# A change to a kernel

A Trainium2 kernel in raw Bass. Each change is traced through the code before it is run; then its result is given, and at the end why.

## The inputs

From the reference program:

~~~python
D_MODEL = 1024
BATCH = 1
SEQ = 256
DEPTH = 2
CHUNK = 64
N_A = DEPTH // 2
N_B = DEPTH - N_A
HGRN_EXPAND = 128
HGRN_HEADS = D_MODEL // 128
HGRN_FDIM = HGRN_HEADS * HGRN_EXPAND
HGRN_VDIM = D_MODEL // HGRN_HEADS
DIFF_HEADS = D_MODEL // 128
DIFF_HEAD_DIM = D_MODEL // DIFF_HEADS // 2
Q_BLOCK = 128
REL_BUCKETS = 32
REL_MAX_DIST = 128
D_FF = 4 * D_MODEL
EPS = 1e-6
NEG_INF = -1e30
DEPTH_2 = 1
PLE_DIM = 256
MIX_WIDTH = D_MODEL
ATTN_WIDTH = MIX_WIDTH // 2
CONV_WIDTH = MIX_WIDTH - ATTN_WIDTH
V_DIM = 64
NOPE_DIM = 64
ROPE_DIM = 32
N_ATTN_HEADS = ATTN_WIDTH // V_DIM
Q_RANK = D_MODEL // 4
KV_RANK = D_MODEL // 4
N_CONV_GROUPS = 8
CONV_K = 3
IN_COLS = Q_RANK + KV_RANK + ROPE_DIM + 3 * CONV_WIDTH
D_FF_2 = ((8 * D_MODEL // 3 + 255) // 256) * 256
ROPE_THETA = 10000.0
_drawn_inputs = setup_inputs
def setup_inputs(seed=0):
    out = dict(first_inputs(seed))
    for name, value in second_inputs(seed + 1).items():
        if name != "x":
            out[name + "_2"] = value
    return out
def setup_inputs(seed=0):
    import zlib
    import numpy as np
    out = dict(_drawn_inputs(seed))
    spreads = {}
    factors = {'b_norm_pre': 3.206,
     'q_norm_2': 8.0,
     'kv_norm_2': 3.491,
     'attn_group_norm_2': 3.529,
     'conv_group_norm_2': 3.605,
     'ffn_post_norm_2': 3.006,
     'ple_norm_2': 4.9}
    for name, (base, spread) in spreads.items():
        noise = np.random.default_rng([zlib.crc32(name.encode()), seed]).standard_normal(out[name].shape)
        drawn = base * np.exp(spread * noise) if base else spread * noise
        out[name] = __import__('jax').numpy.asarray(drawn.astype(out[name].dtype))
    for name, factor in factors.items():
        out[name] = (out[name] * factor).astype(out[name].dtype)
    return out
~~~

## The kernel

This version passes the check below. Parts that the changes do not touch are left out, as marked.

~~~python
import math
from contextlib import ExitStack
import numpy as np
import concourse.bass as bass
from concourse import mybir
F32 = mybir.dt.float32
F32R = mybir.dt.float32r
I32 = mybir.dt.int32
U32 = mybir.dt.uint32
ALU = mybir.AluOpType
ACT = mybir.ActivationFunctionType
AX = mybir.AxisListType
P = 128
D = 1024
S = 256
KT = D // P
FF = 4 * D
FF2 = 2816
HEADS = 8
# ... lines 20 to 29 left out
LB_CLAMP = -80.0
T_IDENT = 0
# ... lines 32 to 53 left out
        same = (s // (2 * b)) == (q // (2 * b))
# ... lines 55 to 82 left out
STREAM = [("q", 1, 4), ("f", 1, 4), ("i", 1, 4), ("g", 1, 4), ("a_out", 1, 4), ("up0", 1, 16), ("down0", 4, 4),
          ("k", 1, 4), ("v", 1, 4), ("bq", 1, 4), ("b_out", 1, 4), ("up1", 1, 16), ("down1", 4, 4),
          ("in2", 1, 5), ("uq", 0, 4), ("ukv", 0, 6), ("cx", 1, 4), ("ple", 0, 4), ("out2", 1, 4), ("gu", 1, 22),
          ("down2", 3, 4), ("pg", 1, 4)]
TOKEN_MAJOR = {"i": 4, "v": 4, "ukv": 2}
UNIT0, PAIR0, COPY0 = {}, {}, {}
_u = _p = _c = 0
for _name, _per, _pairs in STREAM:
    UNIT0[_name], PAIR0[_name], COPY0[_name] = _u, _p, _c
# ... lines 92 to 97 left out
NORM_LIST = [("x", 4), ("gate", 4), ("a_post", 4), ("m0_pre", 4), ("m0_post", 4), ("kv_b", 4), ("sub", 4),
             ("b_post", 4), ("m1_pre", 4), ("m1_post", 4), ("mix_pre", 4), ("cq", 1), ("ckv", 1), ("conv", 2),
             ("att", 2), ("ple", 4), ("mix_post", 4), ("f_pre", 4), ("f_post", 4)]
NORM, SQ0 = {}, {}
_s = 0
for _n, (_name, _pairs) in enumerate(NORM_LIST):
# ... lines 104 to 109 stand in the diff
_s = _n = 0
for _name, _pairs in XS_LIST:
    XS0[_name], XN0[_name] = _s, _n
    _s += _pairs
# ... lines 114 to 116 left out
def layered_kernel(nc, a, out):
    ctx = ExitStack()
    with ctx:
# ... lines 120 to 132 left out
        xs = sb("xs", [P, KT, 2 * S], F32R)
        mo = sb("mo", [P, KT, S])
        sq = sb("sq", [P, KT, S])
# ... lines 136 to 139 left out
        rstd = sb("rstd", [P, S])
# ... lines 141 to 170 left out
        hg = over("hg", [P, HEADS, S], F32, 3 * K8)
        hv = over("hv", [P, 2, D], F32, 4 * K8)
# ... lines 173 to 203 left out
        ple = over("ple", [P, KT, S], F32, 10 * K8)
        rowbuf = over("rowbuf", [P, 2, D], F32, 0)
        ps = ctx.enter_context(nc.psum_tensor("ps", [P, 8, 512], F32))
        NS, B5, B6, B7 = 4, 5, 6, 7
        rel_dram = nc.dram_tensor("rel_rows", [16, REL], F32, kind="Internal").ap()
        def sem(name):
            return ctx.enter_context(nc.semaphore(name))
        raw_in = [sem(f"raw_in{i}") for i in range(SLOTS)]
        hi_ready = sem("hi_ready")
        lo_ready = sem("lo_ready")
        w_used = sem("w_used")
        small_ready = sem("small_ready")
        pair_copied = sem("pair_copied")
# ... lines 217 to 222 stand in the diff
        h_head = sem("h_head")
        h_ready = sem("h_ready")
        h_first = sem("h_first")
        xn_ready = sem("xn_ready")
# ... lines 227 to 235 left out
        rstd_ready = sem("rstd_ready")
        spread = sem("spread")
        rcol_turned = sem("rcol_turned")
# ... lines 239 to 251 left out
        f_sum, f_ln, f_dif, k_exp = sem("f_sum"), sem("f_ln"), sem("f_dif"), sem("k_exp")
# ... lines 253 to 256 left out
        f_raw, g_raw, g_silu = sem("f_raw"), sem("g_raw"), sem("g_silu")
# ... lines 258 to 261 left out
        aq_zero, aq_ready = sem("aq_zero"), sem("aq_ready")
# ... lines 263 to 278 left out
        ident = table[:, T_IDENT:T_IDENT + P]
# ... lines 280 to 383 left out
        def _(pe):
            mm = nc.tensor.matmul
            def quantum(s, kt0, nk, last_kt, x, kind, pset, kk0=0):
                hi, lo = w_hi[:, s, :].rearrange("p (k n) -> p k n", k=4), w_lo[:, s, :].rearrange("p (k n) -> p k n", k=4)
                for kk in range(kk0, kk0 + nk):
                    kt = kt0 + kk
                    first, last = kt == 0, kt == last_kt
                    for n in range(2):
                        bank = 2 * pset + n
                        if kind == "feat":
# ... lines 394 to 397 left out
                            else:
                                mm(ps[:, bank, 0:S], lo[:, kk, w], x[:, kt, 0:S], start=False, stop=False)
                                o = mm(ps[:, bank, :], hi[:, kk, w], x[:, kt, :], start=False, stop=last)
                        else:
                            xh = x[:, kt, n * P:(n + 1) * P]
                            xl = x[:, kt, S + n * P:S + (n + 1) * P]
                            mm(ps[:, bank, 0:S], xh, hi[:, kk, :], start=first, stop=False)
                            mm(ps[:, bank, 0:S], xh, lo[:, kk, :], start=False, stop=False)
                            o = mm(ps[:, bank, 0:S], xl, hi[:, kk, :], start=False, stop=last)
                return o
            def first_two(name, x, waits, mid=None):
                u, p = UNIT0[name], PAIR0[name]
                pe.wait_ge(pair_summed, p)
                for b, k2 in ((0, 0), (1, 0), (0, 1), (1, 1), (0, 2), (0, 3), (1, 2), (1, 3)):
                    part = k2 // 2
                    if b == 1 and k2 == 2 and mid is not None:
                        mid()
                    if k2 % 2 == 0:
                        pe.wait_ge(lo_ready, 2 * (u + b) + part + 1)
                    if b == 0:
                        waits(2 * k2, 2)
# ... lines 419 to 424 left out
            def stream(name, x, kinds=("feat",), per=1, pairs=4, body_pairs=2, peel=0, last_kt=KT - 1, waits=None,
                       mid=None, two=False):
                peel = max(peel, int(two))
                u0, p0 = UNIT0[name], PAIR0[name]
                if mid is not None:
                    peel = max(peel, 1)
                def body(i):
                    if two and isinstance(i, int) and i == 0:
                        first_two(name, x, waits, mid)
                        return
                    for b in range(body_pairs):
                        pr = i * body_pairs + b + p0
                        pset = (p0 + b) % 2
                        wait(pe, pair_summed, pr - 1)
                        for j in range(per):
                            du = b * per + j
                            for part in range(2):
                                u = u0 + du + i * (body_pairs * per)
                                s = slot_of(u0, du, part)
                                wait(pe, lo_ready, 2 * u + part + 1)
                                kt0 = 8 * j + 4 * part
                                nk = min(4, last_kt + 1 - kt0)
                                if waits is not None:
                                    waits(kt0, nk)
                                quantum(s, kt0, nk, last_kt, x, kinds[b % len(kinds)], pset).then_inc(w_used, 1)
                        if mid is not None and isinstance(i, int) and i == 0 and b == 0:
                            mid()
                times(pe, pairs // body_pairs, body, peel)
            def xs_wait(name):
                def w(kt0, nk):
                    pe.wait_ge(xs_ready, XS0[name] + (kt0 + nk) // 2)
# ... lines 456 to 471 stand in the diff
            for g in range(4):
                if g % 2 == 0:
                    pe.wait_ge(x_in[g // 2], 16)
                for t in range(2):
                    for m in range(2):
                        o = nc.tensor.transpose(ps[:, 4 + g, t * S + m * P:t * S + (m + 1) * P],
                                                xrow[:, m, (2 * g + t) * P:(2 * g + t + 1) * P], ident)
                o.then_inc(x_turned, 1)
                if g == 1:
                    pe.wait_ge(pre_in, 16)
                    nc.tensor.transpose(ps[:, 3, 0:KT], vrow_pre[:, :], ident[0:KT, 0:KT]).then_inc(pre_turned, 1)
# ... lines 483 to 492 stand in the diff
                    .then_inc(vec_turned, 1)
                pe.wait_ge(small_in, 32)
                pe.wait_ge(tab2_in, 16)
                mm(ps[0:16, B6, :], relb[:, :], table[0:32, T_BUCKET:T_BUCKET + REL], start=True, stop=True)\
# ... lines 497 to 502 stand in the diff
                    pe.wait_ge(lvl_mul, n)
                else:
                    pe.wait_ge(k_done, 4)
                    pe.wait_ge(q_silu, 4)
                m = lvl_m[:, n % 2, :].rearrange("p (h t) -> p h t", h=HEADS)
                for half in range(2):
                    for quad in range(2):
# ... lines 510 to 513 left out
                        for hh in range(4):
                            hd = 4 * quad + hh
                            tok = slice(half * P, (half + 1) * P)
                            lhs = (hk if n == 0 else m)[:, hd, tok]
                            rhs = (hq if n == 0 else m)[:, hd, tok]
                            o = mm(ps[:, NS + c % 4, hh * P:(hh + 1) * P], lhs, rhs, start=True, stop=True)
                        o.then_inc(lvl_scored, 1)
            def outer_level():
# ... lines 522 to 524 left out
                for quad in range(2):
                    c = 4 * n + quad
                    pe.wait_ge(lvl_taken, c - 3)
                    for hh in range(4):
                        hd = 4 * quad + hh
                        o = mm(ps[:, NS + c % 4, hh * P:(hh + 1) * P], m[:, hd, 0:P], m[:, hd, P:S],
                               start=True, stop=True)
                    o.then_inc(lvl_scored, 1)
            def one_pair(name, j, kind, x, waits=None):
                u, p = UNIT0[name] + j, PAIR0[name] + j
                wait(pe, pair_summed, p - 1)
                for part in range(2):
                    pe.wait_ge(lo_ready, 2 * u + part + 1)
                    if waits is not None:
                        waits(4 * part, 4)
                    quantum((2 * u + part) % SLOTS, 4 * part, 4, KT - 1, x, kind, p % 2).then_inc(w_used, 1)
            for j in range(4):
                one_pair("i", j, "tok", xs)
            for j in range(8):
                level(j)
                if j % 2 == 0:
                    one_pair("g", j // 2, "feat", xs)
# ... lines 547 to 549 left out
            def spread_heads(name):
                pe.wait_ge(rstd_ready, 2 if name == "gate" else 4)
                for j in range(4):
                    for t in range(2):
                        o = mm(ps[:, j, t * S:(t + 1) * S], row_pick[:, 2 * j + t, :], rstd2[:, :],
                               start=True, stop=True)
                    o.then_inc(spread, 1)
            for j in range(4):
                wait(pe, o_copied, j - 1)
                for t in range(2):
                    hd, at = 2 * j + t, t * S
                    v0 = hv[:, 0, hd * P:(hd + 1) * P]
                    v1 = hv[:, 1, hd * P:(hd + 1) * P]
                    bank = B5 + j % 2
                    mm(ps[:, bank, at:at + P], v0, acc0[:, hd, 0:P], start=True, stop=True)
                    mm(ps[:, bank, at + P:at + S], v0, acc0[:, hd, P:S], start=True, stop=False)
                    o = mm(ps[:, bank, at + P:at + S], v1, acc1[:, hd, :], start=False, stop=True)
                o.then_inc(o_ready, 1)
            sums("gate")
            pe.wait_ge(pair_summed, PAIR0["g"] + 4)
            pe.wait_ge(picks_ready, 1)
            spread_heads("gate")
            pe.wait_ge(xn_ready, XN0["hgrn"] + 4)
            stream("a_out", xs, waits=xs_wait("hgrn"), two=True)
            sums("a_post")
            stream("up0", xs, pairs=16, waits=xs_wait("m0"), mid=lambda: sums("m0_pre"), two=True)
            def us_wait(first):
                def w(kt0, nk):
                    pe.wait_ge(us_ready, first + (kt0 + nk) // 2)
# ... lines 579 to 591 stand in the diff
            pe.wait_ge(hankel_in, 16)
            pe.wait_ge(hankel_done, 2)
            def scores(c):
                hd, qt = c // 2, c % 2
                wait(pe, prob_ready, c - 3)
                keys = S if qt else P
                for m in range(2):
                    o_ap = ps[:, c % 4, m * S:m * S + keys]
                    mm(o_ap, table[:, T_FLIP:T_FLIP + P], hankel[:, 2 * hd + m, S - keys:S], start=True, stop=False)
                    o = mm(o_ap, aq[m][:, hd, qt * P:(qt + 1) * P], ak[:, hd, 0:keys], start=False, stop=True)
                o.then_inc(scores_ready, 1)
            def turn(c, banks):
# ... lines 604 to 606 left out
                for kt in range(qt + 1):
                    o = nc.tensor.transpose(ps[:, banks[c % len(banks)], kt * P:(kt + 1) * P],
                                            attn[:, c % 4, kt * P:(kt + 1) * P], ident)
                o.then_inc(attn_turned, 1)
            def values(hd, c, v):
                pe.wait_ge(attn_copied, c + 1)
                if c < 16:
                    pe.wait_ge(o_copied, 4 + hd // 2)
                elif hd > 1:
                    pe.wait_ge(lo_taken, hd // 2)
                at = (hd % 2) * S
                t = attn_t[:, hd % 2, :, :]
                mm(ps[:, B7, at:at + P], v[0], t[:, 0, 0:P], start=True, stop=True)
                mm(ps[:, B7, at + P:at + S], v[0], t[:, 0, P:S], start=True, stop=False)
                o = mm(ps[:, B7, at + P:at + S], v[1], t[:, 1, P:S], start=False, stop=True)
                if hd % 2:
# ... lines 623 to 625 left out
            def values1(hd):
                values(hd, 2 * hd + 1, [av[:, m, hd * P:(hd + 1) * P] for m in range(2)])
                if hd % 2 and hd > 1:
                    sum_pair("sub", hd // 2 - 1)
            for c in range(3):
                scores(c)
            pe.wait_ge(ms_ready, NORM["sub"])
# ... lines 633 to 639 left out
            sum_pair("sub", 3)
            spread_heads("sub")
            pe.wait_ge(xn_ready, XN0["attn"] + 4)
            stream("b_out", xs, waits=xs_wait("attn"), two=True)
            sums("b_post")
            stream("up1", xs, pairs=16, waits=xs_wait("m1"), mid=lambda: sums("m1_pre"), two=True)
            stream("down1", us, per=4, waits=us_wait(16), last_kt=FF // P - 1)
            sums("m1_post")
            first_two("in2", xs, xs_wait("mix"), lambda: sums("mix_pre"))
# ... lines 649 to 694 left out
            def scores2(c):
                hd, qt = c // 2, c % 2
# ... lines 697 to 722 left out
            short("ple", xs_s, 4, tiles, "p")
            def m_wait(kt0, nk):
                pe.wait_ge(xs_ready, XS0["att"] + (kt0 + nk) // 2)
            stream("out2", xs, waits=m_wait, mid=lambda: sums("ple"), two=True)
            sums("mix_post")
            stream("gu", xs, pairs=22, waits=xs_wait("f"), mid=lambda: sums("f_pre"), two=True)
            stream("down2", us, per=3, waits=us_wait(32), last_kt=FF2 // P - 1)
            sums("f_post")
            stream("pg", xs, waits=xs_wait("last"), two=True)
# ... lines 732 to 740 left out
        def _(act):
# ... lines 742 to 804 left out
            def squares(name, src, ready_sem, ready, pairs=None, rows_src=None):
                s0 = SQ0[name]
                for j in range(SQ_PAIRS[name] if pairs is None else pairs):
                    square(name, j, src[:, 2 * j:2 * j + 2, :], ready_sem, ready + j + 1)
            def square(name, j, src, ready_sem, ready):
                s0 = SQ0[name]
# ... lines 811 to 813 left out
                wait(act, sq_used, s0 + j - 3)
                fn(sq[:, 2 * k:2 * k + 2, :], src, ACT.Square).then_inc(sq_ready, 1)
# ... lines 816 to 828 left out
            def take_heads(c):
# ... lines 830 to 835 left out
                act.wait_ge(sq_used, SQ0[name] + j - 3)
                fn(sq[:, 2 * k:2 * k + 2, :], src, ACT.Square).then_inc(sq_ready, 1)
                act.wait_ge(sq_ready, SQ0[name] + j + 1)
# ... lines 839 to 842 left out
            def residual(name_post, name_pre, r, wcol):
                root(name_post)
                high_w(xs, wcol, r)
# ... lines 846 to 855 left out
            high_w(xs, V_A_PRE, None)
# ... lines 857 to 859 left out
            def one(name, j, copies=True, scale=1.0):
                u, p = UNIT0[name] + j, PAIR0[name] + j
                hi(u + 2, part=0)
                if copies:
                    copy_second(None, w_used, 2 * (u + 1), p % 2, p - 1, scale)
                hi(u + 2, part=1)
            root_tables()
            one("q", 0)
            root("x")
            silu_tables()
            for j in range(4):
                if j:
                    one("q", j)
# ... lines 873 to 883 left out
            ta, tb = lvl_d[:, 0, :].rearrange("p (h t) -> p h t", h=HEADS), lvl_d[:, 1, :].rearrange("p (h t) -> p h t", h=HEADS)
            def f_post(j):
                pr = slice(2 * j, 2 * j + 2)
                act.wait_ge(f_sum, j + 1)
                link(fn(ta[:, pr, :], hg[:, pr, :], ACT.Abs))
                link(fn(ta[:, pr, :], ta[:, pr, :], ACT.Exp, scale=-1.0))
                fn(ta[:, pr, :], ta[:, pr, :], ACT.Ln, bias=1.0)
                link(fn(tb[:, pr, :], tb[:, pr, :], ACT.Exp, scale=-1.0))
                for t in range(2):
                    o = fn(tb[:, 2 * j + t, :], tb[:, 2 * j + t, :], ACT.Ln, scale=small[:, 16 + 2 * j + t:17 + 2 * j + t],
                           bias=1.0)
                o.then_inc(f_ln, 1)
            def k_post(j):
# ... lines 897 to 907 stand in the diff
                if n < N_LEVELS and LEVELS[n - 1] < CHUNK:
                    v = d.rearrange("p (a s b) -> p a s b", s=2, b=LEVELS[n - 1])
                    fn(v[:, :, 0, :], v[:, :, 0, :], ACT.Exp, scale=-1.0)
# ... lines 911 to 920 stand in the diff
                if j % 2 == 0:
                    u, p = UNIT0["g"] + j // 2, PAIR0["g"] + j // 2
                    hi(u + 2, part=0)
                    if j + 3 <= N_LEVELS:
# ... lines 925 to 930 left out
            for j in range(4):
                act.wait_ge(g_raw, j + 1)
                fn(hg[:, 2 * j:2 * j + 2, :], hg[:, 2 * j:2 * j + 2, :], ACT.Silu).then_inc(g_silu, 1)
# ... lines 934 to 936 left out
            root("gate")
            for j in range(4):
                high("hgrn", j, mo, xs)
            def product_to_mo(name, post_name, copy_only=False):
                for j in range(4):
                    one(name, j)
                    square(post_name, j, mo[:, 2 * j:2 * j + 2, :], pair_summed, PAIR0[name] + j + 1)
            def deep_to_mo(name, per, post_name, folds=None):
                u0, p0 = UNIT0[name], PAIR0[name]
# ... lines 946 to 956 left out
            def up_post(first):
                def post(i, b):
                    act.wait_ge(u_ready, i + first + 1)
# ... lines 960 to 962 left out
            product_to_mo("a_out", "a_post")
            residual("a_post", "m0_pre", 0, V_M0_PRE)
            steps("up0", pairs=16, post=up_post(0), root_of="m0_pre")
            deep_to_mo("down0", 4, "m0_post", 0)
            residual("m0_post", "kv_b", 1, V_KV)
            one("k", 0)
            root("kv_b")
            high_w(xs_b, V_B_PRE, 1)
            for j in range(1, 4):
                one("k", j)
            for j in range(4):
                one("v", j, copies=False)
            for j in range(4):
                one("bq", j, scale=(D // HEADS // 2) ** -0.5)
# ... lines 977 to 984 left out
            def turned(c, banks):
                act.wait_ge(attn_turned, c + 1)
                hd, qt = c // 2, c % 2
                if hd % 8 >= 2:
                    n = (hd % 8) // 2
                    act.wait_ge(o_ready if hd % 2 else head_done, (4 * (1 + (c >= 16)) if hd % 2 else 4 * (c >= 16)) + n)
# ... lines 991 to 1063 left out
            for j in range(4):
# ... lines 1065 to 1067 left out
                fn(xs[:, 2 * j:2 * j + 2, 0:S], src[:, 2 * (j % 2):2 * (j % 2) + 2, :], ACT.Copy).then_inc(xs_hi, 1)
# ... lines 1069 to 1096 left out
            for j in range(4):
                wait_h(act, 5, j)
                fn(xs[:, 2 * j:2 * j + 2, 0:S], h[:, 2 * j:2 * j + 2, :], ACT.Copy).then_inc(xs_hi, 1)
# ... lines 1100 to 1107 left out
        def _(dve):
# ... lines 1109 to 1114 left out
            def lo(unit, reg=0, stepu=0, part=0):
                if isinstance(reg, int):
                    unit, reg, stepu = unit + reg * stepu, 0, 0
                if unit >= N_UNITS:
                    return
                g0 = 2 * unit + part
                s = g0 % SLOTS
                dve.wait_ge(hi_ready, g0 + 1 + reg * (2 * stepu))
                raw, hi, dst = w_raw[:, s, :], w_hi[:, s, :].bitcast(F32), w_lo[:, s, :]
                def sub(d, x, y):
                    return v.tensor_tensor(d, x, y, ALU.subtract)
                if unit == UNIT0["in2"] + 2 and stepu == 0:
                    r = raw[:, 0:4 * ROPE].rearrange("p (k n) -> p k n", k=4)
                    d = dst.rearrange("p (k c n) -> p k c n", k=4, c=8)
                    g = hi.rearrange("p (k c n) -> p k c n", k=4, c=8)
                    for c in range(3):
                        sub(d[:, :, c, :], r, g[:, :, c, :])
                    sub(d[:, :, 3, 0:16], r[:, :, 16:32], g[:, :, 3, 0:16])
                    sub(d[:, :, 3, 16:32], r[:, :, 0:16], g[:, :, 3, 16:32])
                    for c in range(4, 8):
                        o = sub(d[:, :, c, :], r, g[:, :, c, :])
                elif unit == UNIT0["uq"] and stepu == 0:
                    r = raw[:, 0:AH * QD].rearrange("p (h n) -> p h n", h=AH)
                    d = dst.rearrange("p (h n) -> p h n", h=AH)
                    g = hi.rearrange("p (h n) -> p h n", h=AH)
                    sub(d[:, :, 0:QD], r, g[:, :, 0:QD])
                    sub(d[:, :, QD:QD + 16], r[:, :, NOPE + 16:QD], g[:, :, QD:QD + 16])
                    o = sub(d[:, :, QD + 16:P], r[:, :, NOPE:NOPE + 16], g[:, :, QD + 16:P])
                elif unit == UNIT0["ukv"] and stepu == 0:
                    r = raw.rearrange("p (h n) -> p h n", h=AH)
                    n0 = AH * NOPE
                    sub(dst[:, 0:n0].rearrange("p (h n) -> p h n", h=AH), r[:, :, 0:NOPE],
                        hi[:, 0:n0].rearrange("p (h n) -> p h n", h=AH))
                    o = sub(dst[:, n0:].rearrange("p (h n) -> p h n", h=AH), r[:, :, NOPE:],
                            hi[:, n0:].rearrange("p (h n) -> p h n", h=AH))
                else:
                    o = sub(dst, raw, hi)
                o.then_inc(lo_ready, 1)
# ... lines 1153 to 1157 left out
            def one(name, j, dst, take=None):
                u, p = UNIT0[name] + j, PAIR0[name] + j
                lo(u + 2, part=0)
                dve.wait_ge(pair_copied, COPY0[name] + j + 1)
                if take is None:
                    total(p % 2, dst).then_inc(pair_summed, 1)
                else:
                    take(p % 2)
                lo(u + 2, part=1)
            def one_r(name, j, dst, done=None, pre=None, rows_=P, scale=None, low_late=False):
                u, p = UNIT0[name] + j, PAIR0[name] + j
                lo(u + 2, part=0)
                if pre is not None:
                    lo(u + 2, part=1)
                    pre()
                dve.wait_ge(pair_copied, COPY0[name] + j + 1)
                total(p % 2, dst, scale=scale).then_inc(pair_summed, 1)
                dve.wait_ge(pair_summed, p + 1)
                o = v.tensor_tensor(dst, dst, rstd2x(), ALU.mult)
                if done is not None:
                    o.then_inc(done, 1)
                if pre is None and not low_late:
                    lo(u + 2, part=1)
# ... lines 1181 to 1183 left out
            def one_tok(name, j, dst):
                u, p = UNIT0[name] + j, PAIR0[name] + j
                lo(u + 2, part=0)
                dve.wait_ge(w_used, 2 * (u + 1))
                for m in range(2):
                    o = v.tensor_scalar(dst[:, m, :], ps[:, 2 * (p % 2) + m, 0:S], rcol[:, m:m + 1], None, ALU.mult)
                o.then_inc(pair_summed, 1)
                lo(u + 2, part=1)
            def take_rcol(n):
                dve.wait_ge(rcol_turned, n)
                link(v.tensor_copy(rcol[:, :], ps[:, B7, 0:S:P]))
            def norm(name, width, dst=None, told=False):
                dst = rstd if dst is None else dst
                dve.wait_ge(sq_used, SQ0[name] + SQ_PAIRS[name])
                v.tensor_scalar(ms[:, :], ps[:, NS, 0:S], 1.0 / width, EPS, ALU.mult, ALU.add).then_inc(ms_ready, 1)
# ... lines 1199 to 1202 left out
                if told:
                    o.then_inc(rstd_ready, 1)
                    told_count[0] += 1
                    dve.wait_ge(rstd_ready, told_count[0])
# ... lines 1207 to 1209 left out
            def mlp_norm(name):
                norm(name, D)
                link(v.tensor_tensor(fold[:, :], rstd[:, :], rstd[:, :], ALU.mult))
            def weigh(dst, src, wcol, tile, r=None):
                r = rstd if r is None else r
# ... lines 1215 to 1229 left out
            def post(name, wcol, r, xname=None, wnext=None):
                norm(name, D)
                for j in range(4):
                    weigh(mo, mo, wcol, 2 * j)
                    o = weigh(mo, mo, wcol, 2 * j + 1)
                    if j == 0:
                        link(o)
                        v.tensor_tensor(h[:, 0:2, :], h[:, 0:2, :], mo[:, 0:2, :], ALU.add).then_inc(h_head, 1)
                    else:
                        o.then_inc(scaled, 1)
                    if j == 1 and xname is not None:
                        dve.wait_ge(h_head, r + 1)
                        low_w(xname, wnext, xs, 0)
                if xname is not None:
                    for j in range(1, 4):
                        dve.wait_ge(h_ready, 3 * r + j)
                        low_w(xname, wnext, xs, j)
# ... lines 1247 to 1255 left out
            lo(0, part=0)
            low_w("x", V_A_PRE, xs, 0)
            low_w("x", V_A_PRE, xs, 1)
            lo(0, part=1)
            low_w("x", V_A_PRE, xs, 2)
            low_w("x", V_A_PRE, xs, 3)
            lo(1, part=0)
# ... lines 1263 to 1269 stand in the diff
                dve.wait_ge(vec_ready, 1)
                lbv = vec[:, V_LB:V_LB + 8]
                v.tensor_tensor(small[:, 0:8], lbv, lbv, ALU.subtract).then_inc(lb_sub, 1)
                dve.wait_ge(rel_mul, 1)
# ... lines 1274 to 1278 left out
                v.tensor_reduce(lam_cols[:, 0:2], lam_prod[:, :].rearrange("p (a c) -> p a c", a=2), AX.X, ALU.add)\
                    .then_inc(lam_sum, 2)
            def small_work2():
# ... lines 1282 to 1285 left out
                v.tensor_scalar(small[:, 32:40], small[:, 16:24], -1.0, 1.0, ALU.mult, ALU.add).then_inc(lb_ready, 1)
# ... lines 1287 to 1289 left out
                link(v.tensor_scalar(lam_cols[:, 5:6], lam_cols[:, 4:5], -LAM_INIT, None, ALU.add))
                link(v.tensor_scalar(vec[:, V_SUBLN:V_SUBLN + 1], vec[:, V_SUBLN:V_SUBLN + 1], 1.0 - LAM_INIT, None,
                                     ALU.mult))
            def angles():
# ... lines 1294 to 1297 left out
                link(v.tensor_scalar(ang[:, 1, :], ang[:, 0, :], 1.0 / (2 * math.pi), MAGIC, ALU.mult, ALU.add))
# ... lines 1299 to 1302 left out
                for c in (c1, c2, c3):
                    link(v.scalar_tensor_tensor(ang[:, 0, :], ang[:, 1, :], -c, ang[:, 0, :], ALU.mult, ALU.add))
# ... lines 1305 to 1308 left out
                v.tensor_scalar(ang[:, 3, :], ang[:, 1, :], -1.0, math.pi / 2, ALU.mult, ALU.add).then_inc(ang_ready, 1)
            for j in range(4):
                one_r("q", j, hq[:, 2 * j:2 * j + 2, :], done=q_raw, pre=first_norm if j == 0 else None)
# ... lines 1312 to 1319 left out
            ta, tb = lvl_d[:, 0, :].rearrange("p (h t) -> p h t", h=HEADS), lvl_d[:, 1, :].rearrange("p (h t) -> p h t", h=HEADS)
            log_f = lvl_m[:, 0, :].rearrange("p (h t) -> p h t", h=HEADS)
            def f_mid(j):
                pr = slice(2 * j, 2 * j + 2)
                dve.wait_ge(f_ln, j + 1)
                link(v.scalar_tensor_tensor(log_f[:, pr, :], hg[:, pr, :], 0.0, ta[:, pr, :], ALU.min, ALU.subtract))
                v.tensor_tensor(hk[:, pr, :], log_f[:, pr, :], hg[:, pr, :], ALU.subtract).then_inc(f_dif, 1)
                link(v.tensor_tensor(log_f[:, pr, :], log_f[:, pr, :], tb[:, pr, :], ALU.add))
                v.tensor_tensor_scan(hb[:, pr, :].rearrange("p a b -> p (a b)"), table[:, T_SCAN:T_SCAN + 2 * S],
                                     log_f[:, pr, :].rearrange("p a b -> p (a b)"), 0.0, ALU.mult, ALU.add)
            def k_scale(j):
                dve.wait_ge(k_exp, j + 1)
                for t in range(2):
# ... lines 1333 to 1346 stand in the diff
                    dve.wait_ge(lvl_mul, n - 2)
                d = lvl_d[:, n % 2, :]
                if n < N_LEVELS and LEVELS[n - 1] < CHUNK:
                    b = LEVELS[n - 1]
                    x = bflat.rearrange("p (a s) -> p a s", s=2 * b)
                    o = v.tensor_tensor(d.rearrange("p (a s) -> p a s", s=2 * b), x,
                                        x[:, :, b - 1:b].broadcast_to([P, HEADS * S // (2 * b), 2 * b]), ALU.subtract)
                else:
                    x = bflat.rearrange("p (c s) -> p c s", s=CHUNK)
                    y = d.rearrange("p (c s) -> p c s", s=CHUNK)
                    if n < N_LEVELS:
                        o = v.tensor_copy(y[:, 1::2, :], x[:, 1::2, :])
                        o = v.tensor_tensor(y[:, 0::2, :], x[:, 0::2, CHUNK - 1:CHUNK]
                                            .broadcast_to([P, 2 * HEADS, CHUNK]), x[:, 0::2, :], ALU.subtract)
                    else:
                        v.tensor_copy(y[:, 2::4, :], x[:, 2::4, :])
                        v.tensor_tensor(y[:, 3::4, :], x[:, 2::4, CHUNK - 1:CHUNK]
                                        .broadcast_to([P, HEADS, CHUNK]), x[:, 3::4, :], ALU.add)
                        v.tensor_tensor(y[:, 1::4, :], x[:, 1::4, CHUNK - 1:CHUNK]
                                        .broadcast_to([P, HEADS, CHUNK]), x[:, 1::4, :], ALU.subtract)
                        link(v.tensor_tensor(y[:, 0::4, :], x[:, 0::4, CHUNK - 1:CHUNK]
                                             .broadcast_to([P, HEADS, CHUNK]), x[:, 0::4, :], ALU.subtract))
                        o = v.tensor_tensor(y[:, 0::4, :], x[:, 1::4, CHUNK - 1:CHUNK]
                                            .broadcast_to([P, HEADS, CHUNK]), y[:, 0::4, :], ALU.add)
                o.then_inc(lvl_dif, 1)
            def level_take(n):
                if n == N_LEVELS:
                    for quad in range(2):
                        c = 4 * n + quad
                        dve.wait_ge(lvl_scored, c + 1)
                        v.tensor_copy(acc0[:, 4 * quad:4 * quad + 4, P:S],
                                      ps[:, NS + c % 4, :].rearrange("p (h t) -> p h t", h=4)).then_inc(lvl_taken, 1)
# ... lines 1379 to 1381 left out
                for half in range(2):
                    for quad in range(2):
                        c = 4 * n + 2 * half + quad
                        dve.wait_ge(lvl_scored, c + 1)
# ... lines 1386 to 1399 stand in the diff
                if j % 2:
                    lo(UNIT0["g"] + j // 2 + 2, part=1)
                if j + 3 <= N_LEVELS:
                    level_dif(j + 3)
                if j % 2 == 0:
                    one_r("g", j // 2, hg[:, j:j + 2, :], done=g_raw, low_late=True)
            level_take(N_LEVELS)
            def head_norms(name, xname, wcol, told):
                norm(name, P, dst=rstd2, told=True)
                for j in range(4):
                    pr = slice(2 * j, 2 * j + 2)
                    dve.wait_ge(spread, told + j + 1)
                    if name == "gate":
# ... lines 1413 to 1416 left out
                    if j:
                        low(xname, j - 1, mo, xs)
                low(xname, 3, mo, xs)
            head_norms("gate", "hgrn", V_GATE, 0)
            def product_to_mo(name, per=1, folds=None):
                u0, p0, c0 = UNIT0[name], PAIR0[name], COPY0[name]
                for j in range(4):
                    for q in range(per):
                        u = u0 + j * per + q
                        lo(u + 2, part=0)
# ... lines 1427 to 1433 left out
                        lo(u + 2, part=1)
            def up(name, first, pre_name):
                u0, p0, c0 = UNIT0[name], PAIR0[name], COPY0[name]
                def body(i):
                    for b in range(2):
                        pset = (p0 + b) % 2
                        lo(u0 + b + 2, i, 2, 0)
# ... lines 1441 to 1446 left out
                        lo(u0 + b + 2, i, 2, 1)
                        dve.wait_ge(u_hi, first + b + 1 + i * 2)
# ... lines 1449 to 1455 left out
            product_to_mo("a_out")
            post("a_post", V_A_POST, 0, "m0", V_M0_PRE)
            up("up0", 0, "m0_pre")
            product_to_mo("down0", per=4, folds=0)
# ... lines 1460 to 1471 stand in the diff
            scale = (D // HEADS // 2) ** -0.5
            for j in range(4):
                def take(pset, j=j):
                    for m in range(2):
                        r = slice(64 * m, 64 * m + 64)
                        o = v.scalar_tensor_tensor(aq[m][r, 2 * j:2 * j + 2, :], ps[r, 2 * pset:2 * pset + 2, 0:S],
                                                   scale, tmp[r, pset, :, :], ALU.mult, ALU.add)
                    o.then_inc(pair_summed, 1)
                    dve.wait_ge(pair_summed, PAIR0["bq"] + j + 1)
                    for m in range(2):
                        r = slice(64 * m, 64 * m + 64)
                        q = aq[m][r, 2 * j:2 * j + 2, :]
                        o = v.tensor_tensor(q, q, rstd[r, :].rearrange("p (a t) -> p a t", a=1)
                                            .broadcast_to([64, 2, S]), ALU.mult)
                    o.then_inc(aq_ready, 1)
                one("bq", j, None, take)
# ... lines 1488 to 1498 left out
            def combine(c):
# ... lines 1500 to 1507 left out
                v.scalar_tensor_tensor(attn[:, c % 4, 0:keys], p0, srec[:, k, 0:1], p1, ALU.mult, ALU.add)\
# ... lines 1509 to 1515 left out
            head_norms("sub", "attn", V_SUBLN, 4)
            product_to_mo("b_out")
            post("b_post", V_B_POST, 2, "m1", V_M1_PRE)
            up("up1", 16, "m1_pre")
            product_to_mo("down1", per=4, folds=1)
            post("m1_post", V_M1_POST, 3, "mix", V_MIX_PRE)
            one_r("in2", 0, zc[:, 0:2, :], done=zc_ready, pre=lambda: norm("mix_pre", D))
            one_r("in2", 1, zc[:, 2:4, :], done=zc_ready)
            def take_kr(pset):
                v.tensor_tensor(zr[:, :], ps[:, 2 * pset, 0:S], tmp[:, pset, 0, :], ALU.add).then_inc(pair_summed, 1)
                dve.wait_ge(pair_summed, PAIR0["in2"] + 3)
                link(v.tensor_tensor(zr[:, :], zr[:, :], rstd[:, :], ALU.mult))
# ... lines 1528 to 1567 left out
            dve.wait_ge(w_used, 2 * (UNIT0["ukv"] + 1))
# ... lines 1569 to 1573 left out
            v.tensor_copy(pcol[:, :, :], ps[:, B7, :].rearrange("p (a b) -> p a b", a=2)).then_inc(xn_ready, 1)
# ... lines 1575 to 1659 left out
            def gu_body(i):
                for b in range(2):
                    pset = (p0 + b) % 2
                    first = isinstance(i, int) and i == 0 and b == 0
# ... lines 1664 to 1684 left out
            post("f_post", V_F_POST, 5)
            for j in range(4):
                wait_h(dve, 5, j)
                low("last", j, h, xs)
            for j in range(4):
                one("pg", j, mo[:, 2 * j:2 * j + 2, :])
# ... lines 1691 to 1694 left out
                link(v.tensor_tensor(mo[:, pr, :], mo[:, pr, :], ple[:, pr, :], ALU.mult))
                v.tensor_tensor(h[:, pr, :], h[:, pr, :], mo[:, pr, :], ALU.add).then_inc(pg_mul, 1)
# ... lines 1697 to 1700 left out
        def _(pool):
# ... lines 1702 to 1727 left out
            for n in range(1, N_LEVELS + 1):
                pool.wait_ge(lvl_exp, n)
                if n > 2:
                    pool.wait_ge(lvl_scored, 4 * (n - 1))
                b = LEVELS[n - 1] if n < N_LEVELS else P
                d, m = lvl_d[:, n % 2, :], lvl_m[:, n % 2, :]
# ... lines 1734 to 1739 stand in the diff
                    pr = slice(2 * j, 2 * j + 2)
                    g.tensor_tensor(h[:, pr, :], h[:, pr, :], mo[:, pr, :], ALU.add).then_inc(h_ready, 1)
            for j in range(4):
                pool.wait_ge(sq_ready, SQ0["gate"] + j + 1)
# ... lines 1744 to 1766 stand in the diff
        "mlp_norm_post", "mlp_w_up", "mlp_w_down", "p_2", "positions_2", "mix_pre_norm_2", "w_in_2", "q_norm_2",
        "kv_norm_2", "w_uq_2", "w_ukv_2", "conv_w_2", "attn_group_norm_2", "conv_group_norm_2", "w_out_2",
        "mix_post_norm_2", "ffn_pre_norm_2", "w_gate_2", "w_up_2", "w_down_2", "ffn_post_norm_2",
        "w_ple_proj_2", "ple_norm_2", "w_ple_gate_2"]
# ... lines 1771 to 1785 left out
~~~

## The check

Each version is built for the chip and then run in the instruction-level simulator with its race detector on. The run must end, and the outputs must be finite and agree with the reference within bounds. A version can fail by a data race, a semaphore race, a deadlock, NaN or inf, wrong values, a read of memory that it has not written, or a refusal by the build. The simulator fills memory that was never written with NaN and refuses most reads of bytes that still belong to an earlier tile.

## Change 1, to the kernel above

~~~diff
--- before.py
+++ after.py
@@ -104,6 +104,7 @@
     NORM[_name], SQ0[_name] = _n, _s
     _s += _pairs
 SQ_PAIRS = dict(NORM_LIST)
+PRE_ADDED = [x for x, pairs in NORM_LIST if pairs == 4 and x not in ("x", "gate", "sub")]
 XS_LIST = [("x", 4), ("hgrn", 4), ("m0", 4), ("kv", 4), ("b", 4), ("attn", 4), ("m1", 4), ("mix", 4),
            ("cq", 1), ("ckv", 1), ("p", 1), ("att", 2), ("conv", 2), ("f", 4), ("last", 4)]
 XS0, XN0 = {}, {}
@@ -217,6 +218,7 @@
         pair_summed = sem("pair_summed")
         sq_ready = sem("sq_ready")
         sq_used = sem("sq_used")
+        sq_added = sem("sq_added")
         ms_ready = sem("ms_ready")
         guess_ready = sem("guess_ready")
         scaled = sem("scaled")
@@ -456,16 +458,21 @@
                 return w
             def sum_pair(name, j):
                 s0, pairs = SQ0[name], SQ_PAIRS[name]
-                pe.wait_ge(sq_ready, s0 + j + 1)
+                added = name in PRE_ADDED
+                if added and j == 1:
+                    pe.wait_ge(sq_added, PRE_ADDED.index(name) + 1)
+                else:
+                    pe.wait_ge(sq_ready, s0 + j + 1)
                 k = (s0 + j) % 4
                 for t in range(2):
                     hd = 2 * j + t
                     by = table[:, T_PICK + P - hd:T_PICK + 2 * P - hd] if name in ("gate", "sub") else ones
-                    o = mm(ps[:, NS, 0:S], by, sq[:, 2 * k + t, :], start=(hd == 0), stop=(hd == 2 * pairs - 1))
-                o.then_inc(sq_used, 1)
+                    o = mm(ps[:, NS, 0:S], by, sq[:, 2 * k + t, :], start=(hd == (2 if added else 0)),
+                           stop=(hd == 2 * pairs - 1))
+                o.then_inc(sq_used, 2 if added and j == 1 else 1)
             def sums(name):
                 wait(pe, ms_ready, NORM[name])
-                for j in range(SQ_PAIRS[name]):
+                for j in range(int(name in PRE_ADDED), SQ_PAIRS[name]):
                     sum_pair(name, j)
             pe.wait_ge(tab_in, 16)
             xrow = mo[:, :, :].rearrange("p a b -> p (a b)").rearrange("p (m n) -> p m n", m=2)
@@ -483,10 +490,6 @@
             def setup_rest():
                 pe.wait_ge(h_first, 4)
                 sums("x")
-                pe.wait_ge(rstd_ready, 1)
-                for m in range(2):
-                    o = nc.tensor.transpose(ps[:, B7, m * P:(m + 1) * P], rstd[:, m * P:(m + 1) * P], ident)
-                o.then_inc(rcol_turned, 1)
                 pe.wait_ge(vec_in, 16 * N_DMA_VEC)
                 nc.tensor.transpose(ps[:, B5, 0:N_VEC], vrow[:, :], ident[0:N_VEC, 0:N_VEC])
                 nc.tensor.transpose(ps[:, B5, N_VEC:N_VEC + N_VEC2], vrow2[:, :], ident[0:N_VEC2, 0:N_VEC2])\
@@ -497,6 +500,12 @@
                     .then_inc(rel_mul, 1)
             pe.wait_ge(pre_ready, 1)
             stream("q", xs, pairs=8, waits=xs_wait("x"), mid=setup_rest, two=True)
+            def turn_rstd(told):
+                pe.wait_ge(rstd_ready, told)
+                for m in range(2):
+                    o = nc.tensor.transpose(ps[:, B7, m * P:(m + 1) * P], rstd[:, m * P:(m + 1) * P], ident)
+                o.then_inc(rcol_turned, 1)
+            turn_rstd(1)
             def level(n):
                 k_side = hk if n == 0 else None
                 if n > 0:
@@ -579,13 +588,8 @@
                 return w
             stream("down0", us, per=4, waits=us_wait(0), last_kt=FF // P - 1)
             sums("m0_post")
-            def kv_sums():
-                sums("kv_b")
-                pe.wait_ge(rstd_ready, 3)
-                for m in range(2):
-                    o = nc.tensor.transpose(ps[:, B7, m * P:(m + 1) * P], rstd[:, m * P:(m + 1) * P], ident)
-                o.then_inc(rcol_turned, 1)
-            stream("k", xs, waits=xs_wait("kv"), mid=kv_sums, two=True)
+            stream("k", xs, waits=xs_wait("kv"), mid=lambda: sums("kv_b"), two=True)
+            turn_rstd(3)
             stream("v", xs, kinds=("tok",))
             stream("bq", xs_b, waits=xs_wait("b"))
             pe.wait_ge(aq_ready, 4)
@@ -897,11 +901,6 @@
                 pr = slice(2 * j, 2 * j + 2)
                 act.wait_ge(f_dif, j + 1)
                 fn(hk[:, pr, :], hk[:, pr, :], ACT.Exp).then_inc(k_exp, 1)
-            for j in range(4):
-                one("f", j)
-                f_post(j)
-                if j:
-                    k_post(j - 1)
             def level_exp(n):
                 act.wait_ge(lvl_dif, n)
                 d = lvl_d[:, n % 2, :]
@@ -911,10 +910,15 @@
                     fn(v[:, :, 1, :], v[:, :, 1, :], ACT.Exp).then_inc(lvl_exp, 1)
                 else:
                     fn(d, d, ACT.Exp).then_inc(lvl_exp, 1)
-            for j in range(4):
-                one("i", j, copies=False)
-                if j == 0:
-                    k_post(3)
+            for j in range(8):
+                if j < 4:
+                    one("f", j)
+                else:
+                    one("i", j - 4, copies=False)
+                if 1 <= j <= 4:
+                    f_post(j - 1)
+                if 2 <= j <= 5:
+                    k_post(j - 2)
             level_exp(1)
             level_exp(2)
             for j in range(8):
@@ -1263,7 +1267,6 @@
             lo(1, part=1)
             def first_norm():
                 norm("x", D, told=True)
-                take_rcol(1)
             def small_work():
                 dve.wait_ge(vec_turned, 1)
                 v.tensor_copy(vec[:, 0:V_A_PRE], ps[:, B5, 0:V_A_PRE]).then_inc(vec_ready, 1)
@@ -1333,14 +1336,6 @@
                     o = v.tensor_scalar(hk[:, 2 * j + t, :], hk[:, 2 * j + t, :],
                                         small[:, 32 + 2 * j + t:33 + 2 * j + t], None, ALU.mult)
                 o.then_inc(k_done, 1)
-            for j in range(4):
-                one_r("f", j, hg[:, 2 * j:2 * j + 2, :], done=f_raw)
-                dve.wait_ge(f_raw, j + 1)
-                v.tensor_scalar(tb[:, 2 * j:2 * j + 2, :], hg[:, 2 * j:2 * j + 2, :], LB_CLAMP, None, ALU.max)\
-                    .then_inc(f_sum, 1)
-                if j:
-                    f_mid(j - 1)
-                    k_scale(j - 1)
             bflat = hb[:, :, :].rearrange("p h t -> p (h t)")
             def level_dif(n):
                 if n >= 3:
@@ -1386,14 +1381,25 @@
                         dst = acc1[:, 4 * quad:4 * quad + 4, :] if half else acc0[:, 4 * quad:4 * quad + 4, 0:P]
                         v.copy_predicated(dst, mask, ps[:, NS + c % 4, :].rearrange("p (h t) -> p h t", h=4))\
                             .then_inc(lvl_taken, 1)
-            for j in range(4):
-                one_tok("i", j, hv[:, :, S * j:S * (j + 1)])
-                if j == 0:
-                    f_mid(3)
-                    k_scale(3)
+            for j in range(8):
+                if j < 4:
+                    one_r("f", j, hg[:, 2 * j:2 * j + 2, :], done=f_raw, low_late=True)
+                    dve.wait_ge(f_raw, j + 1)
+                    v.tensor_scalar(tb[:, 2 * j:2 * j + 2, :], hg[:, 2 * j:2 * j + 2, :], LB_CLAMP, None, ALU.max)\
+                        .then_inc(f_sum, 1)
+                    lo(UNIT0["f"] + j + 2, part=1)
+                else:
+                    if j == 4:
+                        take_rcol(1)
+                    one_tok("i", j - 4, hv[:, :, S * (j - 4):S * (j - 3)])
+                if 2 <= j <= 5:
+                    f_mid(j - 2)
+                if 3 <= j <= 6:
+                    k_scale(j - 3)
+                if j == 6:
                     dve.wait_ge(k_done, 4)
-                if j >= 1 and j < 3:
-                    level_dif(j)
+                if j >= 6:
+                    level_dif(j - 5)
             dve.wait_ge(acc_zero, 2)
             for j in range(8):
                 level_take(j)
@@ -1460,12 +1466,12 @@
             post("m0_post", V_M0_POST, 1, "kv", V_KV)
             def kv_norm():
                 norm("kv_b", D, told=True)
-                take_rcol(2)
             for j in range(4):
                 one_r("k", j, ak[:, 2 * j:2 * j + 2, :], pre=kv_norm if j == 0 else None)
                 if j == 0:
                     for k in range(4):
                         low_w("b", V_B_PRE, xs_b, k)
+            take_rcol(2)
             for j in range(4):
                 one_tok("v", j, av[:, :, S * j:S * (j + 1)])
             dve.wait_ge(aq_zero, 2)
@@ -1734,6 +1740,11 @@
                 dv, mv, kv, qv = (t.rearrange("p (a s b) -> p a s b", s=2, b=b) for t in (d, m, k_all, q_all))
                 g.tensor_tensor(mv[:, :, 0, :], dv[:, :, 0, :], kv[:, :, 0, :], ALU.mult)
                 g.tensor_tensor(mv[:, :, 1, :], dv[:, :, 1, :], qv[:, :, 1, :], ALU.mult).then_inc(lvl_mul, 1)
+            def add_squares(name):
+                k = SQ0[name] % 4
+                pool.wait_ge(sq_ready, SQ0[name] + 2)
+                first, second = (sq[:, 2 * x:2 * x + 2, :] for x in (k, (k + 1) % 4))
+                g.tensor_tensor(second, second, first, ALU.add).then_inc(sq_added, 1)
             def add(r):
                 for j in range(1, 4):
                     pool.wait_ge(scaled, 3 * r + j)
@@ -1744,23 +1755,37 @@
                 pool.wait_ge(g_silu, j + 1)
                 pr = slice(2 * j, 2 * j + 2)
                 g.tensor_tensor(mo[:, pr, :], mo[:, pr, :], hg[:, pr, :], ALU.mult).then_inc(gated, 1)
+            add_squares("a_post")
             add(0)
+            add_squares("m0_pre")
             pool.wait_ge(rel_out, 16)
+            add_squares("m0_post")
             pool.wait_ge(w_used, 2 * UNIT0["k"])
             pool.sem_inc(hankel_done, 1)
+            pool.wait_ge(sq_added, PRE_ADDED.index("m0_post") + 1)
             for m in range(2):
                 g.memset(aq[m][64 * (1 - m):64 * (1 - m) + 64, :, :], 0.0).then_inc(aq_zero, 1)
                 pool.wait_ge(aq_zero, m + 1)
             add(1)
+            add_squares("kv_b")
+            pool.wait_ge(sq_added, PRE_ADDED.index("kv_b") + 1)
             pool.wait_ge(hankel_in, 16)
             g.memset(hankel[64:P, :, S - CHUNK:S], NEG).then_inc(hankel_done, 1)
             pool.wait_ge(hankel_done, 2)
+            add_squares("b_post")
             add(2)
+            add_squares("m1_pre")
+            add_squares("m1_post")
             add(3)
+            add_squares("mix_pre")
             p_src = a["p_2"][0, 0]
             pool.wait_ge(w_used, 2 * UNIT0["in2"])
             pool.dma_start(prow[:, :, :], p_src.rearrange("(m p) n -> p m n", p=P)).then_inc(p_in, 16)
+            add_squares("ple")
+            add_squares("mix_post")
             add(4)
+            add_squares("f_pre")
+            add_squares("f_post")
             add(5)
 _INS = ["x", "a_norm_pre", "a_norm_post", "a_w_in", "a_lb", "a_gate_norm", "a_w_out", "kv_norm", "w_kv",
         "b_norm_pre", "b_norm_post", "b_w_q", "b_lambda", "b_subln", "b_w_out", "rel_bias", "mlp_norm_pre",
~~~

### Trace

1. Hunks in order.
 - `PRE_ADDED`: four-pair norms except x, gate, sub.
 - New semaphore `sq_added`.
 - `sum_pair`/`sums`: pair 0 skipped for those norms, pair 1 waits `sq_added`, start at hd 2, `sq_used` +2; bank `NS`.
 - `setup_rest` loses the rstd transposes into `B7`; `turn_rstd(1)` comes after stream "q", and `turn_rstd(3)` after stream "k".
 - ACT: f and i loops merged, with `f_post` one step late and `k_post` two.
 - DVE: `take_rcol` leaves both norm closures; f and i merged, with `f_mid` two late, `k_scale` three late and `level_dif(1)`, `(2)` at j = 6, 7.
 - Pool: `add_squares` writes `sq`; two own waits on `sq_added`.

2. Names and counts. From `NORM_LIST`, SQ0 is x 0, gate 4, a_post 8, m0_pre 12, m0_post 16, kv_b 20, sub 24, b_post 28, m1_pre 32, m1_post 36, mix_pre 40, cq 44, ckv 45, conv 46, att 48, ple 50, mix_post 54, f_pre 58, f_post 62. `PRE_ADDED` is a_post, m0_pre, m0_post, kv_b, b_post, m1_pre, m1_post, mix_pre, ple, mix_post, f_pre, f_post. Pool calls `add_squares` in exactly that order, twelve times, so `PRE_ADDED.index(name) + 1` names the right increment.

3. Do the slots agree? For a_post, k = 0: Pool adds slot 0 into slot 1; PE at j = 1 has k = (8+1)%4 = 1. For ple, k = 2: Pool writes slot 3, and PE at j = 1 reads 51%4 = 3. PE then reads 52%4 = 0 and 53%4 = 1. Every square enters the sum once. Start falls on hd 2, stop on hd 7, and pair 1 is the first matmul in `sums`, so the accumulation is complete.

4. Can ACT overwrite slot 0 while Pool reads it? The next writer, m0_pre j = 0, waits `sq_used` >= 12-3 = 9. The count is 8 after gate, then jumps to 10 with pair 1's matmul, which waited for `sq_added`, hence for Pool's read. j = 1 waits 10, j = 2 waits 11, j = 3 waits 12. DVE's `norm` waits SQ0 + 4 = 12, and 2+1+1 = 4 is reached. The same holds from kv_b to sub: sub j = 0 waits 21 and gets 22. Pool's own read waits `sq_ready` >= SQ0+2, so both pairs have landed. The +2 on a compute instruction matches an accepted form, `.then_inc(lam_sum, 2)`.

5. Operand legality: `g.tensor_tensor(second, second, first, ALU.add)` is on F32 SBUF slices, in place, partition by partition. The Trainium skill's GPSIMD page warns that Pool instructions do not act as a barrier between cores; here each core touches only its own partitions, and PE waits on the completion semaphore. No PSUM operand appears.

6. Can Pool's new waits block something PE needs? a_post: squares come from a_out pairs, after `gated`; then `add(0)` needs `scaled`, which needs the a_post norm, already freed. m0_pre's squares need h after `add(0)`, which precedes it. m0_post waits 18, from down0's early pairs; Pool sits before `w_used, 2 * UNIT0["k"]`, which all of down0 meets without Pool. kv_b follows `add(1)`; the `hankel_in` wait comes after it. mix_pre follows `add(3)` and precedes the wait on `2 * UNIT0["in2"]`. ple, mix_post, `add(4)`, f_pre, f_post, `add(5)` follow production order. No cycle shows.

7. Moved transposes: what did the removed waits order? In `setup_rest`, B5 and B6 are now written without `rstd_ready` first. Their old contents are the x transposes. `pe.wait_ge(h_first, 4)` stands first, and `first_two` calls `mid` only after b = 0 has run k2 = 0..3 with `waits(2*k2, 2)`, so `xs_ready` for all eight tiles is passed. That guards the banks.

8. B7 and `turn_rstd(1)`. "q" with pairs=8 covers q and f. PE then waits `rstd_ready` 1, transposes, and runs i. Level scoring reaches bank NS + 3 = 7 at c = 3. Does DVE read B7 before that? `level(0)` waits `k_done, 4`, which comes from `k_scale(3)` at j = 6; `take_rcol(1)` stands at j = 4 on the same DVE queue, with `link`. Ordered. `rstd` itself is not rewritten by gate (dst `rstd2`); a_post comes far later. Its first consumer of `rcol` is `one_tok("i", 0)`, just after.

9. `turn_rstd(3)`: told norms are x 1, gate 2, kv_b 3, sub 4, so 3 is kv_b. `take_rcol(2)` waits two `rcol_turned`, after the four k pairs and before `one_tok("v", ...)`. PE reaches it after the k stream, and the lo and sums of DVE that this stream needs are issued by then. The next printed B7 writers are `values`, which come after PE has waited `aq_ready, 4`, given by DVE after v. Bank 7 is free meanwhile, since streams use 0 to 3. No norm stands between kv_b and bq on DVE, so `rstd` stays intact for bq.

10. Merged f/i loops, run by hand.
 - j = 0: ACT `one("f",0)`; DVE f 0, `f_sum` 1.
 - j = 1: ACT f 1, `f_post(0)` gives `f_ln` 1; DVE f 1.
 - j = 2: ACT f 2, `f_post(1)`, `k_post(0)` waits `f_dif` 1, from DVE's `f_mid(0)` in step 2, which needs `f_ln` 1 from ACT step 1 and DVE's own f 2, fed by ACT's f 2 earlier in that step.
 - j = 3: `k_scale(0)` waits `k_exp` 1 from ACT step 2.
 - j = 5: ACT i 1, `k_post(3)` waits `f_dif` 4; DVE `one_tok("i",1)` needs hi from ACT's i 1, which precedes, then `f_mid(3)`.
 - j = 6: `k_scale(3)` waits `k_exp` 4, from ACT step 5.
 Each helper runs for 0..3 exactly once, and no step waits on a later step of the other engine.

11. The explicit `lo(UNIT0["f"] + j + 2, part=1)` pairs with `low_late=True`: one part-1 call per unit, after part 0, so `lo_ready` stays in order. PE for f j+2 needs this; DVE's f j does not wait for that product.

12. Do delayed readers collide with new writers? `level_dif(1)` writes `lvl_d[1]`, which is tb, at j = 6; the last tb read is `f_mid(3)` at j = 5, and ACT's tb work is behind `f_ln` 4. `level_dif(2)` writes ta at j = 7, later still. `hb` from the scan is read after `dve.wait_ge(k_done, 4)`, whose increments follow the scan. Pool writes `lvl_m[0]` (log_f) only after `lvl_exp` 2. `hv` now receives i 1 before `f_mid(3)`, but `hv`, `hk`, `hb`, `lvl_d` and `lvl_m` are all needed together through the levels, so they cannot share bytes; `hg` is at another offset, 3*K8 against 4*K8.

13. Weighing. The hidden `hi`, slot counts and ACT lines between 873 and 883 were not judged. The riskiest new access is Pool's read of a norm's pair-0 slot, which PE no longer reads; it is closed by pair 1's matmul waiting on `sq_added` and then giving `sq_used` +2, ahead of ACT's next write. No fault was met, so the forecast is a pass, with the remaining doubt on unseen lines.

Verdict before the run: it passes the check (chance of passing: 88 in 100).

### Result

The version passed the check.

## Why change 1 passed

A near version failed with a data race:

~~~text
RaceCondition: Serialization hazard (Pool instruction with Q7 core 4 writing SBUF partitions 64-79 then Pool instruction with Q7 core 0 writing SBUF partitions 64-79): the earlier instruction is Pool instruction #60 and engine Pool is only synchronized with Pool instructions through #59 when the current instruction issues; two Q7 cores both reading, or both writing, the same 16 SBUF partitions at the same time can corrupt data and hang the Pool engine (seen on trn2 hardware). Make the Pool engine wait for the earlier instruction's completion before it issues the current one.
Earlier instruction:
[cut]
~~~

From that version to this one:

~~~diff
--- before.py
+++ after.py
@@ -1763,4 +1763,5 @@
             pool.wait_ge(w_used, 2 * UNIT0["k"])
             pool.sem_inc(hankel_done, 1)
+            pool.wait_ge(sq_added, PRE_ADDED.index("m0_post") + 1)
             for m in range(2):
                 g.memset(aq[m][64 * (1 - m):64 * (1 - m) + 64, :, :], 0.0).then_inc(aq_zero, 1)
@@ -1768,4 +1769,5 @@
             add(1)
             add_squares("kv_b")
+            pool.wait_ge(sq_added, PRE_ADDED.index("kv_b") + 1)
             pool.wait_ge(hankel_in, 16)
             g.memset(hankel[64:P, :, S - CHUNK:S], NEG).then_inc(hankel_done, 1)
~~~

The easiest place to break is on Pool, where `add_squares` now stands just before memsets that start at partition 64. `add_squares` writes `second` over all partitions from start 0, so core 4 serves partitions 64-79. `g.memset(aq[m][64 * (1 - m):64 * (1 - m) + 64, :, :], 0.0)` at m = 0, and `g.memset(hankel[64:P, :, S - CHUNK:S], NEG)`, start at 64, so core 0 serves those partitions.

The message gives the rule: two cores must not both read, or both write, the same 16 partitions at once, so Pool must wait for the earlier instruction; it speaks of partitions, not of buffers. The GPSIMD page of the Trainium skill adds that consecutive Pool instructions are no barrier between cores.

`pool.wait_ge(w_used, 2 * UNIT0["k"])` does not wait for the m0_post add, since PE runs `sums("m0_post")` only after the down0 stream; what raises `hankel_in` is not printed, so whether `pool.wait_ge(hankel_in, 16)` covers the kv_b add cannot be read here. The two lines `pool.wait_ge(sq_added, PRE_ADDED.index(...) + 1)`, for m0_post and kv_b, each wait for the add before them, and they are all that differs from the near version. Its message, core 4 writing 64-79 and then core 0 writing 64-79, fits both places. Instruction #60 is likely the m0_post add, which comes first; the message does not name it. In the earlier kernel `add_squares` did not exist.

On a chip. No chip run of this version is shown, and a pass in the simulator leaves that open.

The trace in hindsight. The forecast was right, but no step closed the real risk. Step 1 lists "two own waits on `sq_added`" and step 6 asks only whether Pool's new waits block; their purpose is never found.

Step 5 is false as applied to Pool's order: "here each core touches only its own partitions". The first `aq` memset and the `hankel` memset start at 64, where core 0 serves 64-79, which core 4 serves in the add.

Step 13 therefore names the slot-0 read as riskiest, while the near version's run failed on the Pool writes.

The SQ0 values, slots, `sq_used` counts and loop trips in steps 2 to 4 and 10 recount correctly. The pass settles step 13's doubt about unseen `hi` and ACT lines for the simulator only.

To carry over. When a Pool instruction is added next to one whose operand starts at another partition, count the cores from each operand's start, and check that Pool itself waits for the earlier one's completion wherever different cores serve the same 16 partitions, even if the buffers differ.
